# A change to a kernel

A Trainium2 kernel in raw Bass. Each change is traced through the code before it is run; then its result is given, and at the end why.

## The inputs

From the reference program:

~~~python
D_MODEL = 1024
BATCH = 1
SEQ = 1024
DEPTH = 1
HEAD_DIM = 64
NSA_HEADS = 8
NSA_KV_HEADS = 2
NSA_GROUP = NSA_HEADS // NSA_KV_HEADS
CMP_LEN = 32
CMP_STRIDE = 16
CMP_HIDDEN = 256
SEL_BLOCK = 64
SEL_TOPN = 16
NSA_WINDOW = 512
SEL_QBLK = 64
FORCE_SCORE = 1e4
DIL_PAIRS = ((128, 1), (512, 4), (2048, 16))
N_DIL_GROUPS = 3
DIL_HEADS_PER_GROUP = 4
DIL_HEADS = N_DIL_GROUPS * DIL_HEADS_PER_GROUP
QBLK = 128
NUM_BUCKETS = 32
REL_MAX_DIST = 2048
N_BIAS_HEADS = NSA_HEADS + DIL_HEADS
N_EXPERT_GROUPS = 4
EXPERTS_PER_GROUP = 8
N_EXPERTS = N_EXPERT_GROUPS * EXPERTS_PER_GROUP
TOPK_IN_GROUP = 2
D_EXPERT = 512
MOE_ROW_BLOCK = 256
RMS_EPS = 1e-6
NSA_Q_W = NSA_HEADS * HEAD_DIM
NSA_KV_W = 3 * 2 * NSA_KV_HEADS * HEAD_DIM
NSA_GATE_W = 3 * NSA_HEADS
DIL_QKV_W = 3 * DIL_HEADS * HEAD_DIM
MERGE_W = 2 * D_MODEL
IN_W = NSA_Q_W + NSA_KV_W + NSA_GATE_W + DIL_QKV_W + MERGE_W
NSA_OUT_W = NSA_HEADS * HEAD_DIM
DIL_OUT_W = DIL_HEADS_PER_GROUP * HEAD_DIM
def setup_inputs(seed: int = 0) -> dict:
    key = jax.random.key(seed)
    ks = jax.random.split(key, 24)
    def nrm(k, shape, s):
        return jax.random.normal(k, shape, jnp.float32) * s
    return {
        "x": nrm(ks[0], (BATCH, SEQ, D_MODEL), 1.0),
        "c": nrm(ks[1], (BATCH, D_MODEL), 1.0),
        "rel_bias": nrm(ks[2], (NUM_BUCKETS, N_BIAS_HEADS), 0.2),
        "ada_w": nrm(ks[3], (DEPTH, D_MODEL, 6 * D_MODEL), D_MODEL ** -0.5),
        "ada_b": nrm(ks[4], (DEPTH, 6 * D_MODEL), 0.01),
        "norm1": 1.0 + nrm(ks[5], (DEPTH, D_MODEL), 0.02),
        "norm2": 1.0 + nrm(ks[6], (DEPTH, D_MODEL), 0.02),
        "w_in": nrm(ks[7], (DEPTH, D_MODEL, IN_W), D_MODEL ** -0.5),
        "cmp_pos": nrm(ks[8], (DEPTH, 2, CMP_LEN, HEAD_DIM), 0.1),
        "cmp_w1": nrm(ks[9], (DEPTH, 2, CMP_LEN * HEAD_DIM, CMP_HIDDEN), (CMP_LEN * HEAD_DIM) ** -0.5),
        "cmp_w2": nrm(ks[10], (DEPTH, 2, CMP_HIDDEN, HEAD_DIM), CMP_HIDDEN ** -0.5),
        "w_up_nsa": nrm(ks[11], (DEPTH, NSA_OUT_W, D_MODEL), NSA_OUT_W ** -0.5),
        "w_up_dil": nrm(ks[12], (DEPTH, DIL_OUT_W, D_MODEL), DIL_OUT_W ** -0.5),
        "w_o": nrm(ks[13], (DEPTH, D_MODEL, D_MODEL), D_MODEL ** -0.5),
        "router_wg": nrm(ks[14], (DEPTH, D_MODEL, N_EXPERT_GROUPS), D_MODEL ** -0.5),
        "router_bg": nrm(ks[15], (DEPTH, N_EXPERT_GROUPS), 0.01),
        "router_we": nrm(ks[16], (DEPTH, D_MODEL, N_EXPERTS), D_MODEL ** -0.5),
        "router_be": nrm(ks[17], (DEPTH, N_EXPERTS), 0.01),
        "exp_w1": nrm(ks[18], (DEPTH, N_EXPERTS, D_MODEL, D_EXPERT), D_MODEL ** -0.5),
        "exp_w3": nrm(ks[19], (DEPTH, N_EXPERTS, D_MODEL, D_EXPERT), D_MODEL ** -0.5),
        "exp_w2": nrm(ks[20], (DEPTH, N_EXPERTS, D_EXPERT, D_MODEL), D_EXPERT ** -0.5),
        "norm_f": 1.0 + nrm(ks[21], (D_MODEL,), 0.02),
    }
def setup_inputs(seed=0):
    import zlib
    import numpy as np
    out = dict(_drawn_inputs(seed))
    spreads = {}
    factors = {'norm1': 2.962,
     'router_bg': 60.8,
     'router_be': 13.49,
     'norm_f': 7.519,
     'norm2': 2.945,
     'cmp_pos': 3.398}
    for name, (base, spread) in spreads.items():
        noise = np.random.default_rng([zlib.crc32(name.encode()), seed]).standard_normal(out[name].shape)
        drawn = base * np.exp(spread * noise) if base else spread * noise
        out[name] = __import__('jax').numpy.asarray(drawn.astype(out[name].dtype))
    for name, factor in factors.items():
        out[name] = (out[name] * factor).astype(out[name].dtype)
    return out
~~~

## The kernel

This version passes the check below. Parts that the changes do not touch are left out, as marked.

~~~python
from contextlib import ExitStack
import numpy as np
import concourse.bass as bass
from concourse import mybir
ALU = mybir.AluOpType
ACT = mybir.ActivationFunctionType
F32 = mybir.dt.float32
I32 = mybir.dt.int32
U32 = mybir.dt.uint32
AX = mybir.AxisListType.X
P = 128
BANK = 512
D = 1024
KD = D // P
S = 1024
NT = S // P
DH = 64
NSA_H, NSA_KV = 8, 2
DIL_G, DIL_H = 3, 4
# ... lines 20 to 23 left out
CMP_LEN, CMP_STRIDE, CMP_HID = 32, 16, 256
NC = (S - CMP_LEN) // CMP_STRIDE + 1
LP = CMP_LEN // 2
DIL = ((128, 1), (512, 4), (2048, 16))
NG, EPG, NE = 4, 8, 32
DE = 512
KE = DE // P
# ... lines 31 to 45 left out
R_Q, R_CK, R_CV, R_SK, R_WK, R_DQ = 0, 512, 640, 768, 896, 1024
# ... lines 47 to 57 left out
K_W = 705
# ... lines 59 to 62 left out
def shape_constants():
    small = np.zeros((P, K_W), np.float32)
# ... lines 65 to 105 left out
    def inc(self, instruction):
        instruction.then_inc(self.sem, 1)
        self.n += 1
        return self.n
    def wait(self, engine):
        engine.wait_ge(self.sem, self.n)
class Core:
# ... lines 113 to 118 left out
        self.psum = ctx.enter_context(nc.psum_tensor("psum", [P, 8, BANK], F32))
# ... lines 120 to 134 left out
        self.d_xn = dram("d_xn", (S, D))
        self.d_sum = dram("d_sum", (S, D))
        self.d_mod = dram("d_mod", (2, D))
    def sbuf(self, ctx, name, shape, dt=F32):
        return ctx.enter_context(self.nc.sbuf_tensor("sb_" + name, shape, dt))
# ... lines 140 to 147 left out
    def clear_semaphores(self, numbers):
        with self.nc.Block() as block:
            @block.gpsimd
            def _(pool):
                first = min(numbers)
                while first <= max(numbers):
# ... lines 154 to 156 left out
                    pool.sem_clear(range(first, last + 1))
                    first = min([n for n in numbers if n > last], default=last + 1)
def idle_products(pe, k, bank, n):
    for _ in range(n):
# ... lines 161 to 416 left out
def stage_projections(k, hT, vS, vD, gates, room, kc, vc, spare, ahead):
    nc = k.nc
    with ExitStack() as mem:
# ... lines 420 to 464 left out
        bank = lambda g, i: (7 * g + i) % 8
# ... lines 466 to 494 left out
        def _(pool):
# ... lines 496 to 501 left out
            for kv in range(2):
                pool.wait_ge(s_store[kv], 16 * (CMP_PAIR + 1))
                src = k.d_qk[R_CK + P * kv:R_CK + P * (kv + 1), :].rearrange("(h d) t -> d h t", d=DH)
                pool.dma_start(kT2[0:DH, kv], src).then_inc(s_kT, 16)
                pool.dma_start(kT2[DH:P, kv, :, 0:S - 1], src[:, :, 1:S]).then_inc(s_kT, 16)
            pool.wait_ge(s_kT, 64)
            for kv in range(2):
                for lp in range(LP):
                    src = kT2[:, kv, :, 2 * lp:2 * lp + CMP_STRIDE * (NC - 1) + 1:CMP_STRIDE]
                    dst = blk[:, kv, lp, :].rearrange("p (h c) -> p h c", h=NSA_KV)
                    col = 72 + LP * kv + lp
                    pool.tensor_scalar(dst, src, k.vecT[:, col:col + 1], None, ALU.add).then_inc(s_blk, 1)
# ... lines 514 to 519 left out
        def _(act):
            for g, (col, col2, row, scale) in enumerate(pairs):
# ... lines 522 to 524 left out
                act.activation(m1, k.psum[:, bank(g, M1), :], ACT.Copy, scale=scale).then_inc(s_m1, 1)
# ... lines 526 to 733 left out
        return next(s for s, mine in enumerate(self.chunks) if mine[-1][0] >= c)
    def of(self, s, engine):
        return [(c, part) for c, part in self.chunks[s] if self.engine[c] == engine]
def stage_nsa(k, vS, gates, kc, vc, o_nsa, q, ahead, turned):
    assert S // 64 <= 16
    nc = k.nc
    with ExitStack() as mem:
# ... lines 741 to 752 left out
        small = sb("small", [P, 2, 3, 6])
# ... lines 754 to 758 left out
        CMP, SEL, WIN = 0, 1, 2
        order = lambda i: range(NT) if i % 2 == 0 else reversed(range(NT))
# ... lines 761 to 763 left out
        width = lambda t, kind: NC if kind == CMP else P * ntiles(t, kind)
# ... lines 765 to 768 left out
        before = [sum(2 * len(kinds) for _, _, kinds in steps[:s]) for s in range(NS + 1)]
# ... lines 770 to 773 left out
        def bias(s, n, x):
            i, t, kinds = steps[s]
# ... lines 776 to 792 left out
        def _(pe):
            pe.wait_ge(s_keys, 64)
            for s in range(NS + 2):
                if s < NS:
                    i, t, kinds = steps[s]
# ... lines 798 to 816 left out
                if 0 <= v < NS:
                    kinds = steps[v][2]
# ... lines 819 to 828 left out
                if 0 <= v < NS:
                    i, t, kinds = steps[v]
                    if v % 2 == 0 and v >= 2:
                        pe.wait_ge(s_fin, v // 2)
                    for c, part in turns.chunks[v]:
                        pe.wait_ge(s_copied[turns.engine[c]], turns.count[c])
                        for pos, (x, n, j) in enumerate(part):
                            kind = kinds[n]
# ... lines 837 to 846 left out
        def _(act):
# ... lines 848 to 853 left out
            for s in range(NS + 1):
                mine = turns.of(s - 1, 0) if s >= 1 else []
                if s < NS:
                    i, t, kinds = steps[s]
# ... lines 858 to 869 left out
        def _(dve):
            dve.wait_ge(s_clear, 4)
            for s in range(NS + 3):
# ... lines 873 to 891 left out
                if s < NS:
                    i, t, kinds = steps[s]
                    if s % (2 * NT) == 0:
                        dve.wait_ge(s_b[i % 2], 96 * (i // 2 + 1))
                    for x in range(2):
                        for n, kind in enumerate(kinds):
                            no, w, off = soft_no(s, n, x), width(t, kind), offset(t, kind)
                            dve.wait_ge(s_scores, score_no(s, len(kinds) - 1, x))
# ... lines 900 to 902 left out
                            src = k.psum[:, 2 * x:2 * x + 2, :].rearrange("p a b -> p (a b)")[:, off:off + w]
# ... lines 904 to 926 left out
def stage_dilated(k, vD, spare, turned, hold):
    nc = k.nc
    with ExitStack() as mem:
# ... lines 930 to 949 left out
        def ntiles(s, m):
            n, slot = steps[s]
# ... lines 952 to 955 left out
        def score_keys(s, m, half):
            n, slot = steps[s]
            slot = slot + m
# ... lines 959 to 1001 left out
        def _(pe):
            for s in range(NS + 2):
                if s < NS:
                    n, slot = steps[s]
# ... lines 1006 to 1028 left out
                if 0 <= v < NS:
                    n, slot = steps[v]
# ... lines 1031 to 1046 left out
        def _(act):
# ... lines 1048 to 1053 left out
            for s in range(NS + 1):
                mine = turns.of(s - 1, 0) if s >= 1 else []
                if s < NS:
                    n, slot = steps[s]
# ... lines 1058 to 1068 left out
        def _(dve):
            for s in range(NS + 3):
                v = s - 3
                if 0 <= v:
                    n, slot = steps[v]
# ... lines 1074 to 1077 left out
                if s < NS:
                    n, slot = steps[s]
                    if slot == 0:
                        dve.wait_ge(s_in[n] if n else k.s_set0, 48)
                    for x in range(2):
                        for m in range(2):
# ... lines 1084 to 1088 left out
                            dve.tensor_tensor_reduce(probs[s % 3][x][:, 2 * P * m:2 * P * m + w],
                                                     k.psum[:, 2 * (s % 2) + x, 2 * P * m:2 * P * m + w],
                                                     score_bias(s, m, x), -1.0, FLOOR, ALU.add, ALU.min,
                                                     stage[n][:, slot + m, x, DH + 1:DH + 2]).then_inc(s_biased, 1)
# ... lines 1093 to 1098 left out
class Hold:
    def __init__(self, k, ctx):
        self.all = k.front[:, 6 * S:6 * S + 2 * 2 * KD * P + 2 * 6 * P]
        W, N = 2 * KD * P, 4 * P
        self.wm = [self.all[:, W * s:W * (s + 1)].rearrange("p (g k c) -> p g k c", g=2, k=KD) for s in range(2)]
        self.wn = [self.all[:, 2 * W + N * s:2 * W + N * (s + 1)].rearrange("p (k c) -> p k c", k=4) for s in range(2)]
        first = 2 * W + 2 * N
# ... lines 1106 to 1119 left out
def stage_merge(k, hT, oT, o_nsa, room, mT, g1row, g2row, w_o, hold, s_wo):
    nc = k.nc
    with ExitStack() as mem:
        k.stage = mem
        sb = lambda n, s, d=F32: k.sbuf(mem, "g_" + n, s, d)
        HB, HK = BANK // 2, KD // 2
# ... lines 1126 to 1156 left out
        bank = lambda c, i: (7 * c + i) % 4
# ... lines 1158 to 1188 left out
        def _(dve):
# ... lines 1190 to 1205 left out
            def add(c, i, dst, src):
                dve.wait_ge(s_done, done(c, i))
                dve.tensor_tensor(dst, k.psum[:, bank(c, i), :], src, ALU.add).then_inc(s_used, 1)
# ... lines 1209 to 1229 left out
            def join_group(g):
                wide = w[:, g].unsqueeze(3).to_broadcast([P, NT, DIL_H, DH])
# ... lines 1232 to 1332 left out
        def _(act):
# ... lines 1334 to 1339 left out
            for c in range(KD):
# ... lines 1341 to 1343 left out
                act.copy(m1, k.psum[:, bank(c, M1), :]).then_inc(s_m1, 1)
# ... lines 1345 to 1352 left out
        def _(pe):
            def turn(ns):
                for n in ns:
# ... lines 1356 to 1360 left out
                    for q in range(4):
                        t = 4 * tg + q
                        src = o_nsa[:, t, c * P:(c + 1) * P] if c < 4 else \
                            o_dil[:, t].rearrange("p h d -> p (h d)")[:, (c - 4) * P:(c - 3) * P]
                        mm = pe.transpose(k.psum[:, 4 + n % 4, q * P:(q + 1) * P], src, k.ident)
                    mm.then_inc(s_tr, 1)
            def product(c, i, wt, x):
# ... lines 1368 to 1371 left out
                for kk in range(HK):
                    mm = pe.matmul(k.psum[:, bank(c, i), :], wt[:, kk, :], x[:, kk, :], start=(kk == 0), stop=(kk == HK - 1))
                mm.then_inc(s_done, 1)
            def ups(c, half):
                t = slice(half * BANK, (half + 1) * BANK)
# ... lines 1377 to 1401 left out
            for c in range(KD + 1):
# ... lines 1403 to 1420 left out
                    product(c, M7, sums[:, 2], tok[2])
                if c >= 1:
                    ups(c - 1, 1)
                if c < KD:
                    pe.wait_ge(s_tok, 4)
# ... lines 1426 to 1432 stand in the diff
RING = 10
SPARE = RING - 2
# ... lines 1435 to 1446 stand in the diff
    with ExitStack() as mem:
        k.stage = mem
        sb = lambda n, s, d=F32: k.sbuf(mem, "h_" + n, s, d)
        xn = [room[:, i * D:(i + 1) * D] for i in range(2)]
        x2T = [room[:, (2 + i) * D:(3 + i) * D].rearrange("p (k t) -> p k t", k=KD) for i in range(2)]
        tmp = [room[:, 4 * D + i * BANK:4 * D + (i + 1) * BANK] for i in range(2)]
        HK, NPAIR = KD // 2, NT // 2
# ... lines 1454 to 1456 left out
        wide = lambda at: k.front[:, at:at + HK * BANK].rearrange("p (k n) -> p k n", k=HK)
        t1, t2 = wide(2 * 4 * D), wide(2 * 4 * D + HK * BANK)
# ... lines 1459 to 1467 left out
        bank = lambda u, i: (7 * u + i) % 4
# ... lines 1469 to 1473 left out
        small = room[:, 6 * D:]
# ... lines 1475 to 1477 left out
        def scratch(*shape):
            n = 1
            for d in shape:
                n *= d
            flat = small[:, at[0]:at[0] + n]
            at[0] += n
            assert at[0] <= small.shape[1]
            names = " ".join(f"a{i}" for i in range(len(shape)))
            sizes = {f"a{i}": d for i, d in enumerate(shape)}
            return flat.rearrange(f"p ({names}) -> p {names}", **sizes) if len(shape) > 1 else flat
        wrs = scratch(KD, NG + NE)
        rbs = scratch(NG + NE)
        logits = scratch(NT, NG + NE)
        gmax, se, pg, gm_, dv, ev, es, er = (scratch(NT) for _ in range(8))
        dl, el, eq, cand, one, gmask = (scratch(NT, NG) for _ in range(6))
        lem = scratch(NT, NE)
        top = scratch(NT, 8)
        ef = scratch(NT, 2)
        both = scratch(NT + 1, NE)
        key, diag, above, hotr = (scratch(NE) for _ in range(4))
        ssa, ssb, part, var, std, rstd = (scratch(NT) for _ in range(6))
# ... lines 1499 to 1516 left out
        def _(sp):
# ... lines 1518 to 1520 left out
            for i, w in enumerate((k.exp_w1, k.exp_w3)):
                sp.dma_start(*expert_matrix(w, slice(0, 1), k.front[:, 4 * D * i:4 * D * (i + 1)], False)
# ... lines 1523 to 1530 left out
            for p, t in enumerate(TILE):
                sp.wait_ge(s_x, max(added(p, 0), added(p, 1)))
                sp.dma_start(k.d_sum[t * P:(t + 1) * P, :], x2[:, t, :]).then_inc(s_sum if t else s_sum0, 16)
                sp.wait_ge(s_xn, p + 1)
                sp.dma_start(k.d_xn[t * P:(t + 1) * P, :], xn[p % 2]).then_inc(s_store[p % 2], 16)
            sp.wait_ge(s_done, done(NPAIR - 1, M3))
            sp.dma_start(*expert_matrix(k.exp_w2, slice(0, 1), k.front[:, 4 * D * 2:4 * D * 3], True)).then_inc(k.s_first[2], 16)
# ... lines 1538 to 1647 left out
        def _(dve):
            const = lambda c, n: k.const[:, c:c + n]
            v = Count(s_v)
            tt, red, ts, stt = dve.tensor_tensor, dve.tensor_reduce, dve.tensor_scalar, dve.scalar_tensor_tensor
# ... lines 1652 to 1665 left out
            def add(u, i, dst, src):
                dve.wait_ge(s_done, done(u, i))
                tt(dst, k.psum[:, bank(u, i), :], src, ALU.add).then_inc(s_used, 1)
# ... lines 1669 to 1688 left out
            def root(t):
                col = slice(t, t + 1)
                dve.wait_ge(s_ss, 2 * t + 1)
                ts(part[:, col], ssa[:, col], 1.0 / D, EPS, ALU.mult, ALU.add).then_inc(s_part, 1)
                dve.wait_ge(s_ss, 2 * t + 2)
                dve.wait_ge(s_part, t + 1)
                stt(var[:, col], ssb[:, col], 1.0 / D, part[:, col], ALU.mult, ALU.add).then_inc(s_var, 1)
# ... lines 1696 to 1702 left out
            def choose(lo, hi):
# ... lines 1704 to 1708 left out
                v.inc(ts(eq[:, r], dl[:, r], 0.0, -4.0, ALU.is_equal, ALU.mult)); v.wait(dve)
# ... lines 1710 to 1714 left out
                v.inc(ts(gmask[:, r], one[:, r], -MASKED, MASKED, ALU.mult, ALU.add)); v.wait(dve)
# ... lines 1716 to 1794 left out
            v.inc(ts(es, ev, 1.0, None, ALU.add)); v.wait(dve)
# ... lines 1796 to 1802 left out
            rank, keyc = chosen.rank[e], chosen.keyc[e]
# ... lines 1804 to 1807 left out
            v.inc(ts(above[e], key[e], keyc, None, ALU.is_gt)); v.wait(dve)
            v.inc(red(rank, above[e], AX, ALU.add)); v.wait(dve)
            ts(hotr[e], k.const[e, K_E32:K_E32 + NE], rank, None, ALU.is_equal).then_inc(s_hotr, 1)
# ... lines 1811 to 1818 left out
        def _(act):
# ... lines 1820 to 1846 left out
            for u in range(NPAIR + 1):
# ... lines 1848 to 1855 left out
                if u < NPAIR:
# ... lines 1857 to 1859 left out
                    act.copy(m1, k.psum[:, bank(u, M1), :]).then_inc(s_m1, 1)
# ... lines 1861 to 1876 left out
class Chosen:
    def __init__(self, k, ctx, rows):
# ... lines 1879 to 1892 left out
        self.off, self.cap, self.delta, self.oend = (cols[:, i:i + 1] for i in range(4))
        self.rank, self.keyc, self.row0 = part(1), part(1), part(NT)
        self.rowhot0 = rows[:, 1, :].rearrange("p (t r) -> p t r", t=NT)
        self.be_i = k.sbuf(ctx, "be_i", [1, NE], I32)
def stage_moe(k, rows, chosen, g2row):
    nc = k.nc
    with ExitStack() as mem:
# ... lines 1900 to 1904 left out
        xg = [sb(f"xg{i}", [P, D]) for i in range(2)]
        xT = [sb(f"xT{i}", [P, KD, P]) for i in range(2)]
        sg = [sb(f"sg{i}", [P, 2, P]) for i in range(2)]
        hT = sb("hT", [P, KE, P])
        ys = [sb(f"ys{i}", [P, D]) for i in range(2)]
        g2half = sb("g2half", [P, BANK])
        warm = sb("warm", [P, 1])
        idx_big = sb("idx_big", [P, NBIG + NOVER], I32)
        idx_small = sb("idx_small", [P, NE - NBIG], I32)
        idx_first = sb("idx_first", [P, 1], I32)
        idx_over = sb("idx_over", [P, 1], I32)
        w_big, w_small, w_over = sb("w_big", [P, NBIG + NOVER]), sb("w_small", [P, NE - NBIG]), sb("w_over", [P, 1])
# ... lines 1917 to 1919 left out
        gate_w = lambda slot: ring[slot].rearrange("p (k n) -> p k n", k=KD)
        down_w = lambda slot: ring[slot].rearrange("p (c n) -> p c n", c=KE)
        spare = rows[:, 2:, :].rearrange("p a b -> p (a b)")
        at = [0]
        def scratch(*shape):
            n = 1
            for d in shape:
                n *= d
            flat = spare[:, at[0]:at[0] + n]
            at[0] += n
            assert at[0] <= (NT - 2) * D
            names = " ".join(f"a{i}" for i in range(len(shape)))
            sizes = {f"a{i}": d for i, d in enumerate(shape)}
            return flat.rearrange(f"p ({names}) -> p {names}", **sizes) if len(shape) > 1 else flat
        hot, wts, be_i = chosen.hot, chosen.wts, chosen.be_i
        diag = scratch(4, NE)
        perexp = ys[1][:, 0:4 * NE].rearrange("p (q e) -> p q e", q=4)
        moving = ys[1][:, 4 * NE:(4 + 3 * NT) * NE].rearrange("p (a b) -> p a b", a=3)
        late, moved, base = (moving[:, i, :].rearrange("p (t e) -> p t e", t=NT) for i in range(3))
        pick = scratch(2, NT, NE)
        dest, quot, unit, row = (scratch(2, NT) for _ in range(4))
        rowhot = ys[0][:, :].rearrange("p (j r) -> p j r", j=2 * NT)
        here, inunit = scratch(2 * NT, UNITS), scratch(2 * NT, 2, UNITS)
# ... lines 1943 to 1949 stand in the diff
        (s_v, s_table0, s_idx0, s_nover, s_start, s_diag, s_perexp, s_rowhot, s_onehots, s_slots, s_idx, s_be, s_nf) = (k.sem("m_" + n) for n in (
            "dve", "first_table", "first_slots", "overs", "over_starts", "expert_diag", "expert_rows", "row_onehots", "slot_onehots", "slots_ps", "slots", "blocks", "norm_f"))
        s_w = [k.sem(f"m_w{i}") for i in range(RING)]
        s_g = [k.sem(f"m_gathered{i}") for i in range(2)]
        s_st, s_zeroed = k.sem("m_summed"), k.sem("m_zeroed")
        (s_turned, s_xT, s_gu, s_silu, s_hid, s_y, s_ys, s_g2) = (k.sem("m_" + n) for n in (
            "turned", "xT", "gate_up", "silu", "hidden", "y", "ys", "g2half"))
        (s_ow, s_og, s_ocopy, s_ot, s_oxT, s_ogu, s_osilu, s_ohid, s_oy, s_oys, s_ost, s_odone) = (k.sem("m_over_" + n) for n in (
            "w", "gathered", "copied", "turned", "xT", "gate_up", "silu", "hidden", "y", "ys", "summed", "done"))
        s_all = k.sem("m_all_summed")
        s_ya = [k.sem(f"m_rows{t}") for t in range(NT)]
        s_fs = k.sem("m_final")
        s_ss, s_var, s_std, s_rstd, s_fin = (k.sem("m_" + n) for n in (
            "ss", "var", "std", "rstd", "fin"))
        s_passed = k.sem("m_pool_passed")
# ... lines 1965 to 1971 stand in the diff
        ROWS0 = UNITS * CAPS
        gathers = lambda b: 16 * (b // 2 + 1)
        nf = ring[4][:, 0:D]
        def extra(eng):
            eng.wait_ge(s_be, 1)
            return eng.value_load(no_i[0:1, 0:1], min_val=0, max_val=NOVER)
        @block.sync
        def _(sp):
            for b in range(1, NE):
                e = sp.value_load(be_i[0:1, order[b]:order[b] + 1], min_val=0, max_val=NE - 1)
                for i, w in enumerate((k.exp_w1, k.exp_w3, k.exp_w2)):
# ... lines 1983 to 1992 left out
                    sp.dma_start(*expert_matrix(w, bass.ds(e, 1), ring[slot_of(b, i)], i == 2)).then_inc(s_w[slot_of(b, i)], 16)
            sp.wait_ge(s_y, NE)
            n = extra(sp)
            with sp.If(n > 0):
                with sp.Fori(0, NOVER) as i:
                    with sp.If(i < n):
                        e = sp.value_load(bo_i[0:1, bass.ds(i, 1)], min_val=0, max_val=NE - 1)
                        sp.wait_ge(s_oy, i + 1)
                        for j, w in enumerate((k.exp_w1, k.exp_w3, k.exp_w2)):
                            sp.dma_start(*expert_matrix(w, bass.ds(e, 1), ring[j], j == 2)).then_inc(s_ow, 16)
            sp.dma_start(nf, k.norm_f.partition_broadcast(P)).then_inc(s_nf, 16)
            sp.wait_ge(s_all, 1)
            for t in range(0, NT, 2):
                sp.dma_start(ya[t], k.d_sum[t * P:(t + 1) * P, :]).then_inc(s_ya[t], 16)
# ... lines 2007 to 2011 left out
        def _(pool):
            halves = k.d_xn.rearrange("s (h d) -> (s h) d", h=2)
            sums = k.d_sum.rearrange("s (h d) -> (s h) d", h=2)
            pool.memset(xg[0][:, :], 0.0).then_inc(s_zeroed, 1)
# ... lines 2016 to 2018 left out
            pool.indirect_dma_start(xg[0][:, :], None, k.d_xn, bass.IndirectOffsetOnAxis(ap=idx_first[:, 0:1], axis=0),
                                    bounds_check=S - 1, oob_is_err=False).then_inc(s_g[0], 16)
            pool.memset(xg[1][:, :], 0.0).then_inc(s_zeroed, 1)
            pool.wait_ge(s_zeroed, 2)
            pool.wait_ge(s_idx, 1)
            def add(b):
                r = order[b]
                pool.wait_ge(s_ys, b + 1)
                if b >= 1:
                    pool.wait_ge(s_st, 16 * b)
                settle(pool, s_passed)
                if isbig[b]:
                    pool.indirect_dma_start(k.d_sum, bass.IndirectOffsetOnAxis(ap=idx_big[:, r:r + 1], axis=0),
                                            ys[b % 2][:, :], None, bounds_check=S - 1, oob_is_err=False, compute_op=ALU.add
                                            ).then_inc(s_st, 16)
                else:
                    pool.indirect_dma_start(sums, bass.IndirectOffsetOnAxis(ap=idx_small[:, r - NBIG:r - NBIG + 1], axis=0),
                                            ys[b % 2][:, 0:BANK], None, bounds_check=2 * (S - 1 + 1) - 1, oob_is_err=False,
                                            compute_op=ALU.add).then_inc(s_st, 16)
            for b in range(1, NE):
                if b >= 2:
                    pool.wait_ge(s_turned, b - 1)
                settle(pool, s_passed)
                r = order[b]
                if isbig[b]:
                    pool.indirect_dma_start(xg[b % 2][:, :], None, k.d_xn,
                                            bass.IndirectOffsetOnAxis(ap=idx_big[:, r:r + 1], axis=0),
                                            bounds_check=S - 1, oob_is_err=False).then_inc(s_g[b % 2], 16)
                else:
                    pool.indirect_dma_start(xg[b % 2][:, 0:BANK], None, halves,
                                            bass.IndirectOffsetOnAxis(ap=idx_small[:, r - NBIG:r - NBIG + 1], axis=0),
                                            bounds_check=2 * S - 1, oob_is_err=False).then_inc(s_g[b % 2], 16)
                if b == 1:
                    pool.wait_ge(s_idx, 2)
                if b >= 3:
# ... lines 2054 to 2060 left out
            with pool.If(n > 0):
                with pool.Fori(0, NOVER) as i:
                    with pool.If(i < n):
                        pool.wait_ge(s_ot, i + 1)
                        pool.wait_ge(s_oys, i + 1)
                        pool.tensor_copy(idx_over[:, :], idx_big[:, bass.ds(i + NBIG, 1)]).then_inc(s_ocopy, 1)
                        pool.tensor_copy(w_over[:, :], w_big[:, bass.ds(i + NBIG, 1)]).then_inc(s_ocopy, 1)
                        pool.wait_ge(s_ocopy, 2 * i + 2)
                        settle(pool, s_passed)
                        pool.indirect_dma_start(xg[0][:, :], None, k.d_xn,
                                                bass.IndirectOffsetOnAxis(ap=idx_over[:, 0:1], axis=0),
                                                bounds_check=S - 1, oob_is_err=False).then_inc(s_og, 16)
                        pool.wait_ge(s_oys, i + 2)
                        settle(pool, s_passed)
                        pool.indirect_dma_start(k.d_sum, bass.IndirectOffsetOnAxis(ap=idx_over[:, 0:1], axis=0),
                                                ys[0][:, :], None, bounds_check=S - 1, oob_is_err=False, compute_op=ALU.add
                                                ).then_inc(s_ost, 16)
                        pool.wait_ge(s_ost, 16 * i + 16)
                        pool.sem_inc(s_odone, 1)
            pool.sem_inc(s_all, 1)
        @block.scalar
# ... lines 2082 to 2088 stand in the diff
                last.then_inc(done, 1)
            act.wait_ge(s_turned, 1)
            modulate(xT[0], width[0], s_xT, range(4))
            modulate(xT[0], width[0], s_xT, range(4, KD))
            for b in range(NE):
                for half in range(2):
# ... lines 2095 to 2097 left out
                    gate = k.psum[:, half, 0:4 * width[b]].rearrange("p (c g n) -> p c g n", c=2, g=2)[:, :, 0, :]
                    act.activation(sg[half][:, :, 0:width[b]], gate, ACT.Silu).then_inc(s_silu, 1)
                    if half == (0 if b else 1) and b + 1 < NE:
                        act.wait_ge(s_turned, b + 2)
                        modulate(xT[(b + 1) % 2], width[b + 1], s_xT)
            n = extra(act)
            with act.If(n > 0):
                with act.Fori(0, NOVER) as i:
                    with act.If(i < n):
                        act.wait_ge(s_ot, i + 2)
                        modulate(xT[0], CAPB, s_oxT)
# ... lines 2109 to 2114 left out
            for t in range(1, NT, 2):
                act.dma_start(ya[t], k.d_sum[t * P:(t + 1) * P, :]).then_inc(s_ya[t], 16)
# ... lines 2117 to 2119 left out
            for t in range(NT):
# ... lines 2121 to 2123 left out
                act.activation(ys[t % 2][:, :], ya[t], ACT.Square, accum_out=ss[:, t:t + 1]).then_inc(s_ss, 1)
# ... lines 2125 to 2130 left out
        def _(dve):
            const = lambda c, n: k.const[:, c:c + n]
            v = Count(s_v)
            tt, red, ts, stt = dve.tensor_tensor, dve.tensor_reduce, dve.tensor_scalar, dve.scalar_tensor_tensor
            e = slice(0, NE)
            off, cap, delta, oend = (a[e] for a in (chosen.off, chosen.cap, chosen.delta, chosen.oend))
            prior = k.psum[:, 7, 0:NT * NE].rearrange("p (t e) -> p t e", t=NT)
# ... lines 2138 to 2147 stand in the diff
            dve.wait_ge(s_table0, 1)
            v.inc(ts(pad0, k.psum[:, 3, 0:1], 0.0, const(K_PAD, 1), ALU.is_equal, ALU.mult)); v.wait(dve)
            v.inc(stt(real0, k.psum[:, 3, 0:1], -1.0, pad0, ALU.add, ALU.add)); v.wait(dve)
            dve.tensor_copy(idx_first[:, :], real0).then_inc(s_idx0, 1)
            dve.wait_ge(s_start, 1)
            v.inc(stt(delta, k.psum[e, 1, 0:1], float(P), off, ALU.mult, ALU.subtract))
            v.inc(tt(oend, k.psum[e, 1, 0:1], nover[e], ALU.add)); v.wait(dve)
            v.inc(ts(delta, delta, cap, float(ROWS0), ALU.subtract, ALU.add)); v.wait(dve)
# ... lines 2156 to 2167 left out
            v.inc(ts(quot, dest, 1.0 / CAPS, 0.5 / CAPS - 0.5, ALU.mult, ALU.add)); v.wait(dve)
            v.inc(ts(unit, quot, ROUND, None, ALU.add)); v.wait(dve)
            v.inc(ts(unit, unit, ROUND, None, ALU.subtract)); v.wait(dve)
            v.inc(stt(row, unit, -float(CAPS), dest, ALU.mult, ALU.add))
            def units(at, inside, first, n):
                v.inc(tt(at, unit.rearrange("p j t -> p (j t)").unsqueeze(2).to_broadcast([P, 2 * NT, n]),
                         const(K_I128 + first, n).unsqueeze(1).to_broadcast([P, 2 * NT, n]), ALU.is_equal)); v.wait(dve)
                for j in range(2):
                    mine = slice(NT * j, NT * (j + 1))
# ... lines 2177 to 2182 left out
            halves = (slice(0, CAPS), slice(CAPS, P))
            pairs = lambda src, half: src[halves[half]].rearrange("p (b two) -> p b two", two=2)[:, :, half]
            def tokens(bank, first, n):
                v.inc(ts(pad[:, first:first + n], k.psum[:, bank, 0:n], 0.0, const(K_PAD, 1), ALU.is_equal, ALU.mult))
                v.wait(dve)
                v.inc(stt(real[:, first:first + n], k.psum[:, bank, 0:n], -1.0, pad[:, first:first + n], ALU.add, ALU.add))
# ... lines 2189 to 2191 left out
            tt(rowhot, row.rearrange("p j t -> p (j t)").unsqueeze(2).to_broadcast([P, 2 * NT, CAPS]),
               const(K_I128, CAPS).unsqueeze(1).to_broadcast([P, 2 * NT, CAPS]), ALU.is_equal).then_inc(s_rowhot, 1)
# ... lines 2194 to 2197 left out
            for half in range(2):
                v.inc(dve.tensor_copy(idx_big[halves[half], 0:NBIG], pairs(real[:, 0:2 * NBIG], half)))
            v.wait(dve)
            ts(idx_small[:, :], real[:, 2 * NBIG:UNITS], 2.0, const(K_HALF, 1), ALU.mult, ALU.add).then_inc(s_idx, 1)
            for half in range(2):
                v.inc(dve.tensor_copy(w_big[halves[half], 0:NBIG], pairs(k.psum[:, 4, UNITS:UNITS + 2 * NBIG], half)))
            v.wait(dve)
            dve.tensor_copy(w_small[:, :], k.psum[:, 4, UNITS + 2 * NBIG:2 * UNITS]).then_inc(s_idx, 1)
            def hidden(b):
                for half in range(2):
# ... lines 2208 to 2210 left out
                    up = k.psum[:, half, 0:4 * width[b]].rearrange("p (c g n) -> p c g n", c=2, g=2)[:, :, 1, :]
                    tt(hT[:, 2 * half:2 * half + 2, 0:width[b]], up, sg[half][:, :, 0:width[b]], ALU.mult
# ... lines 2213 to 2216 left out
            for half in range(2):
                v.inc(dve.tensor_copy(idx_big[halves[half], NBIG:], pairs(real[:, UNITS:], half)))
                v.inc(dve.tensor_copy(w_big[halves[half], NBIG:], pairs(k.psum[:, 7, 2 * NOVER:4 * NOVER], half)))
# ... lines 2220 to 2224 left out
            v.inc(ts(bo_i[:, :], bo[0:1], float(NE - 1), None, ALU.min)); v.wait(dve)
            dve.tensor_copy(no_i[:, :], perexp[0:1, 3, NE - 1:NE]).then_inc(s_be, 1)
            dve.wait_ge(s_be, 1)
            for half in range(2):
                part = slice(CAPS * half, CAPS * (half + 1))
                dve.tensor_copy(g2half[part, :], g2row[part, BANK * half:BANK * (half + 1)]).then_inc(s_g2, 1)
            dve.wait_ge(s_g2, 2)
            for b in range(NE):
                if b >= 1:
                    hidden(b)
                dve.wait_ge(s_y, b + 1)
                if b >= 2:
# ... lines 2237 to 2244 stand in the diff
            dve.sem_inc(s_oys, 1)
            dve.wait_ge(s_st, 16 * NE)
            n = extra(dve)
            with dve.If(n > 0):
                with dve.Fori(0, NOVER) as i:
                    with dve.If(i < n):
# ... lines 2251 to 2257 left out
                        stt(ys[0][:, :], k.psum[:, 4:6, :].rearrange("p a b -> p (a b)"), w_over[:, 0:1], g2row[:, :],
                            ALU.mult, ALU.mult).then_inc(s_oys, 1)
            dve.wait_ge(s_nf, 16)
            def variance(t):
                dve.wait_ge(s_ss, t + 1)
                ts(var[:, t:t + 1], ss[:, t:t + 1], 1.0 / D, EPS, ALU.mult, ALU.add).then_inc(s_var, 1)
            variance(0)
            for t in range(NT):
                if 1 <= t and t + 1 < NT:
                    variance(t + 1)
                col = slice(t, t + 1)
# ... lines 2269 to 2271 left out
                stt(ya[t], ya[t], rstd[:, col], nf, ALU.mult, ALU.mult).then_inc(s_fin, 1)
# ... lines 2273 to 2275 left out
        def _(pe):
# ... lines 2277 to 2281 left out
            pe.matmul(k.psum[0:NE, 1, 0:1], k.const[0:NE, K_TRI:K_TRI + NE], nover[0:NE], start=True, stop=True
# ... lines 2283 to 2287 left out
            def tables(some, inside, n):
                pe.wait_ge(s_onehots, some + 1)
                for j in range(2 * NT):
                    for half in range(2):
                        mm = pe.matmul(k.psum[CAPS * half:CAPS * (half + 1), (4, 7)[some], 0:2 * n], rowhot[:, j, :],
                                       inside[:, j, :, :].rearrange("p a b -> p (a b)"),
# ... lines 2294 to 2300 stand in the diff
                tr.then_inc(done, 1)
            def gate_up(c, w, x, views, rest=None):
                for which in range(2):
                    col = (2 * (c % 2) + which) * w
                    for kk in range(KD):
                        if kk == KD // 2 and which == 0 and rest:
# ... lines 2307 to 2319 stand in the diff
            pe.wait_ge(s_idx0, 1)
            pe.wait_ge(s_g[0], 16)
            turn(xg[0], width[0], s_turned)
            pe.wait_ge(s_rowhot, 1)
            tables(0, inunit, UNITS)
            for b in range(NE):
                views = [gate_w(slot_of(b, 0)), gate_w(slot_of(b, 1))]
# ... lines 2327 to 2333 left out
                for c in range(KE):
                    if c % 2 == 0 and b >= 1:
                        pe.wait_ge(s_hid, 2 * (b - 1) + c // 2 + 1)
                    mm = gate_up(c, width[b], xT[b % 2], views, 2 if b == 0 and c == 0 else None)
                    if c == 1:
                        mm.then_inc(s_gu, 1)
                        if 1 <= b and b + 1 < NE:
                            pe.wait_ge(s_g[(b + 1) % 2], gathers(b + 1))
                            turn(xg[(b + 1) % 2], width[b + 1], s_turned)
                mm.then_inc(s_gu, 1)
                if b == 0:
                    tables(1, inunit_o, 2 * NOVER)
                    pe.wait_ge(s_g[1], gathers(1))
                    turn(xg[1], width[1], s_turned)
                if b >= 2:
                    pe.wait_ge(s_ys, b - 1)
# ... lines 2350 to 2356 left out
                for c in range(KE):
                    if c % 2 == 0:
                        pe.wait_ge(s_hid, 2 * b + c // 2 + 1)
                    mm = down(c, width[b], 4 + 2 * (b % 2), down_w(slot_of(b, 2)))
# ... lines 2361 to 2363 left out
            pe.wait_ge(s_ys, NE)
            n = extra(pe)
            with pe.If(n > 0):
                with pe.Fori(0, NOVER) as i:
                    with pe.If(i < n):
                        pe.wait_ge(s_og, 16 * i + 16)
                        turn(xg[0], CAPB, s_ot)
                        pe.wait_ge(s_oxT, i + 1)
                        pe.wait_ge(s_ow, 48 * i + 48)
                        for c in range(KE):
                            mm = gate_up(c, CAPB, xT[0], [gate_w(0), gate_w(1)])
# ... lines 2375 to 2377 left out
                        for c in range(KE):
                            mm = down(c, CAPB, 4, down_w(2))
                        mm.then_inc(s_oy, 1)
def build(nc, args):
    with ExitStack() as ctx:
# ... lines 2383 to 2388 left out
        rows = k.sbuf(ctx, "rows", [P, KD, S])
# ... lines 2390 to 2393 left out
        g2row = k.sbuf(ctx, "g2row", [P, D])
        with ExitStack() as mix:
            oT = k.front[:, 0:6 * S].rearrange("p (a b) -> p a b", a=6)
# ... lines 2397 to 2413 left out
            mT = k.sbuf(mix, "mT", [P, KD, S])
            g1row = k.sbuf(mix, "g1row", [P, D])
            w_o = k.sbuf(mix, "w_o_sb", [P, KD, D])
            stage_merge(k, rows, oT, o_nsa, room, mT, g1row, g2row, w_o, hold, s_wo)
# ... lines 2418 to 2436 left out
~~~

## The check

Each version is built for the chip and then run in the instruction-level simulator with its race detector on. The run must end, and the outputs must be finite and agree with the reference within bounds. A version can fail by a data race, a semaphore race, a deadlock, NaN or inf, wrong values, a read of memory that it has not written, or a refusal by the build. The simulator fills memory that was never written with NaN and refuses most reads of bytes that still belong to an earlier tile.

## Change 1, to the kernel above

~~~diff
--- before.py
+++ after.py
@@ -1426,7 +1426,8 @@
                     product(c, M4, wm[:, 1, HK:], tok[3])
                     pe.wait_ge(s_sums, 4 * c + 4)
                     product(c, M3, sums[:, 3], quarter(1, 1))
-NBIG, CAPB, CAPS = 13, P, P // 2
+NWIDE, NBIG, CAPB, CAPS = 7, 13, P, P // 2
+CAPW, CAPM = 112, 80
 NOVER = 19
 UNITS = 2 * NBIG + (NE - NBIG)
 NUNITS = UNITS + 2 * NOVER
@@ -1435,12 +1436,14 @@
 ROUND = 12582912.0
 PAD = 4 * S
 def block_order():
-    big, small = iter(range(NBIG)), iter(range(NBIG, NE))
-    kinds = (1, 1, 0, 1, 0, 1, 0, 0) + 3 * (1, 0, 0, 1, 0, 1, 0, 0)
-    return [next(big) if kind else next(small) for kind in kinds]
+    kinds = (1, 2, 0, 1, 0, 2, 0, 0) + 2 * (1, 0, 0, 2, 0, 1, 0, 0) + (2, 0, 0, 1, 0, 2, 0, 0)
+    ranks = (iter(range(NBIG, NE)), iter((0, *range(NWIDE, NBIG))), iter(range(1, NWIDE)))
+    return [next(ranks[kind]) for kind in kinds]
+def capacity(rank):
+    return CAPS if rank >= NBIG else CAPM if rank >= NWIDE or rank == 0 else CAPW
 def expert_matrix(w, e, slot, is_down):
     if is_down:
-        return slot.rearrange("p (c n) -> p c n", c=KE), w[0, e].rearrange("e (k p) n -> p (e k) n", p=P)
+        return slot.rearrange("p (k n) -> p k n", k=KE // 2), w[0, e].rearrange("e (k p q) n -> p (e k) (q n)", p=P, q=2)
     return slot.rearrange("p (h c) -> p h c", h=2), w[0, e].rearrange("e (h p q) n -> p (e h) (q n)", h=2, p=P)
 def stage_out(k, mT, g1row, w_o, x2, chosen, s_wo, room):
     nc = k.nc
@@ -1943,7 +1946,7 @@
         here_o, inunit_o = scratch(2 * NT, 2 * NOVER), sb("inunit_o", [P, 2 * NT, 2, 2 * NOVER])[:, :, :, :]
         pad, real = sb("pad", [P, NUNITS])[:, :], sb("real", [P, NUNITS])[:, :]
         pad0, real0 = scratch(1), scratch(1)
-        cntc, excess, where, big, nover = (scratch(1) for _ in range(5))
+        cntc, excess, where, big, wide, first, nover = (scratch(1) for _ in range(7))
         over = scratch(NT)
         oended = moving[:, :, :].rearrange("p a b -> p (a b)")[:, 0:NOVER * NE].rearrange("p (o e) -> p o e", e=NE)
         bo = sb("bo", [P, NOVER])[:, :]
@@ -1965,7 +1968,7 @@
         block = k.block(mem)
         order = block_order()
         isbig = [r < NBIG for r in order]
-        width = [CAPB if b else CAPS for b in isbig]
+        width = [capacity(r) for r in order]
         slot_of = lambda b, i: (3 * b + i) % RING
         loads = lambda b, i: 16 * ((3 * b + i) // RING + (0 if (3 * b + i) % RING < AHEAD else 1))
         ya = [ring[t // 4][:, (t % 4) * D:(t % 4 + 1) * D] for t in range(NT)]
@@ -2082,7 +2085,7 @@
         def _(act):
             def modulate(dst, w, done, some=range(KD)):
                 for kk in some:
-                    src = (k.psum[:, 2 + kk // 4, (kk % 4) * P:(kk % 4 + 1) * P] if w == CAPB else
+                    src = (k.psum[:, 2 + kk // 4, (kk % 4) * P:(kk % 4) * P + w] if w > CAPS else
                            k.psum[:, 2, (kk % 4) * P + CAPS * (kk // 4):(kk % 4) * P + CAPS * (kk // 4 + 1)])
                     last = act.activation(dst[:, kk, 0:w], src, ACT.Identity, scale=k.rowmod[:, 0, kk:kk + 1],
                                           bias=k.rowmod[:, 1, kk:kk + 1])
@@ -2138,10 +2141,13 @@
             spread = lambda q: perexp[:, q, :].unsqueeze(1).to_broadcast([P, NT, NE])
             rank, keyc = chosen.rank[e], chosen.keyc[e]
             v.inc(ts(cntc[e], keyc, k.const[e, K_KEYC:K_KEYC + 1], 1.0 / NE, ALU.add, ALU.mult))
-            v.inc(ts(big[e], rank, float(NBIG), float(CAPS), ALU.is_lt, ALU.mult))
+            v.inc(ts(big[e], rank, float(NBIG), float(CAPM - CAPS), ALU.is_lt, ALU.mult))
+            v.inc(ts(wide[e], rank, float(NWIDE), float(CAPW - CAPM), ALU.is_lt, ALU.mult))
+            v.inc(ts(first[e], rank, 1.0, float(CAPM - CAPW), ALU.is_lt, ALU.mult))
             v.inc(ts(where[e], rank, float(NBIG), None, ALU.min)); v.wait(dve)
-            v.inc(ts(cap, big[e], float(CAPS), None, ALU.add))
+            v.inc(stt(wide[e], wide[e], float(CAPS), first[e], ALU.add, ALU.add))
             v.inc(ts(off, rank, where[e], float(CAPS), ALU.add, ALU.mult)); v.wait(dve)
+            v.inc(tt(cap, big[e], wide[e], ALU.add)); v.wait(dve)
             v.inc(tt(excess[e], cntc[e], cap, ALU.subtract)); v.wait(dve)
             v.inc(ts(over[e], k.const[e, K_M128:K_M128 + NT], excess[e], None, ALU.is_lt)); v.wait(dve)
             red(nover[e], over[e], AX, ALU.add).then_inc(s_nover, 1)
@@ -2237,8 +2243,9 @@
                     dve.wait_ge(s_st, 16 * (b - 1))
                 y = 4 + 2 * (b % 2)
                 if isbig[b]:
-                    stt(ys[b % 2][:, :], k.psum[:, y:y + 2, :].rearrange("p a b -> p (a b)"), w_big[:, order[b]:order[b] + 1],
-                        g2row[:, :], ALU.mult, ALU.mult).then_inc(s_ys, 1)
+                    some = slice(0, width[b])
+                    stt(ys[b % 2][some, :], k.psum[some, y:y + 2, :].rearrange("p a b -> p (a b)"),
+                        w_big[some, order[b]:order[b] + 1], g2row[some, :], ALU.mult, ALU.mult).then_inc(s_ys, 1)
                 else:
                     stt(ys[b % 2][:, 0:BANK], k.psum[:, y, :], w_small[:, order[b] - NBIG:order[b] - NBIG + 1],
                         g2half[:, :], ALU.mult, ALU.mult).then_inc(s_ys, 1)
@@ -2294,7 +2301,7 @@
                                        start=(j == 0), stop=(j == 2 * NT - 1))
                 mm.then_inc(s_slots, 1)
             def turn(src, w, done):
-                for kk in range(KD if w == CAPB else KD // 2):
+                for kk in range(KD if w > CAPS else KD // 2):
                     first = kk // 4 * BANK + kk % 4
                     tr = pe.transpose(k.psum[:, 2 + kk // 4, (kk % 4) * P:(kk % 4 + 1) * P],
                                       src[:, first:first + 4 * (P - 1) + 1:4], k.ident)
@@ -2307,13 +2314,14 @@
                             pe.wait_ge(s_xT, rest)
                         for h in range(2):
                             part = slice(CAPS * h, CAPS * (h + 1))
+                            first = c // 2 * 2 * P + c % 2 + 2 * CAPS * h
                             mm = pe.matmul(k.psum[part, c // 2, col:col + w],
-                                           views[which][:, kk, c * P + CAPS * h:c * P + CAPS * (h + 1)], x[:, kk, 0:w],
+                                           views[which][:, kk, first:first + 2 * CAPS - 1:2], x[:, kk, 0:w],
                                            start=(kk == 0), stop=(kk == KD - 1))
                 return mm
             def down(c, w, bank, view):
                 for h in range(2):
-                    out = k.psum[:, bank + h, :] if w == CAPB else k.psum[w * h:w * (h + 1), bank, :]
+                    out = k.psum[0:w, bank + h, :] if w > CAPS else k.psum[w * h:w * (h + 1), bank, :]
                     mm = pe.matmul(out, hT[:, c, 0:w], view[:, c, h * BANK:(h + 1) * BANK],
                                    start=(c == 0), stop=(c == KE - 1))
                 return mm
~~~

### Trace

1. The hunks in order.
- Constants: `NWIDE` 7, `CAPW` 112, `CAPM` 80.
- `block_order` gets a third kind; `capacity(rank)` is new.
- `expert_matrix`, down branch: both access patterns of the `exp_w2` load change.
- Scratch: two more columns, `wide` and `first`.
- `width` becomes 64, 80 or 112 per block.
- `modulate`: reads `w` columns of PSUM banks 2 and 3.
- DVE: `cap` is built from `big`, `wide`, `first`.
- DVE: the big-block `stt` writes only partitions `0:width[b]` of `ys`.
- `turn`: the test becomes `w > CAPS`.
- `gate_up`: the stationary columns are taken with step 2.
- `down`: the output is `psum[0:w, bank + h, :]`.

2. `block_order`. Kind 1 occurs 2 + 2·2 + 1 = 7 times, and its iterator holds 0, 7..12, seven ranks. Kind 2 occurs 2 + 2·1 + 2 = 6 times for ranks 1..6. Kind 0 occurs 4 + 10 + 5 = 19 times for ranks 13..31. No iterator runs dry. The order starts 0, 1, 13, 7, 14, 2, so `width` starts 80, 112, 64, 80, 64, 112. The big/small pattern equals the old one.

3. The down load. Does the destination match the source? The slot holds `4 * D` = 4096 floats per partition; `k=KE // 2` gives [128, 2, 2048]. The source has 512 rows = k·128·2, so k = 2 and `(q n)` = 2048, two adjacent rows, contiguous. The shapes agree. `down_w` views the slot as c = 2k + q, so partition p of chunk c holds hidden row 256·(c//2) + 2p + c%2.

4. `gate_up` against that layout. `first = c // 2 * 256 + c % 2 + 128 * h`, slice length 127 with step 2, 64 columns. Output partition 64h + j holds hidden 256·(c//2) + c%2 + 2·(64h + j), the row of step 3. For c = 3, h = 1: first = 385, last column 511, slice end 512, inside the 512 columns. The strided stationary operand is fp32 with a step along the free dimension only; its partitions still come from dim 0. In the block loop `col + w` peaks at 3·112 + 112 = 448, within one bank, and the readers' `0:4 * width[b]` views follow the same packing.

5. `cap`. Rank 0: big 16, wide 32 + 64 − 32 = 64, cap 80. Ranks 1..6: 16 + 96 = 112. Ranks 7..12: 16 + 64 = 80. Ranks 13 and up: 64. All equal `capacity`. `wide[e]` and `first[e]` are written by `ts` ahead of the `v.wait(dve)` on the `where` line; the `stt` on `wide` is covered by the wait on the `off` line, and `cap` has its own wait. The two new scratch columns lie in `rows[:, 2:, :]`, and are written before they are read.

6. Overflow count. Is `NOVER` = 19 still enough? At most 2048 assignments exist, and each overflow block takes 128. An expert at rank r needs more than its capacity to overflow: seven at 81 and six at 113 cost 567 + 678 = 1245; the remaining 803 buy further blocks at 65 each for small ranks, but ranks from 1 on are sorted by count, so ranks 1..12 must hold at least as much. That allows 13 + 12 = 25 blocks in the worst case, above 19, where the old capacities gave 13·129 = 1677 plus 5, 18, or 20 and fewer by other splits. With these inputs many experts would have to exceed capacity at once; the mean count is 64, so this is possible but data-dependent, and `max_val=NOVER` is the bound.

7. `turn` and `modulate`. For w = 80 or 112 all eight transposes write 128 columns each of banks 2 and 3; `modulate` reads the first w and writes `xT[:, kk, 0:w]`, which `gate_up` reads as `x[:, kk, 0:w]`. The overflow path passes `CAPB` = 128 > 64 and takes the wide branch. `xg` is zeroed by `memset` on all partitions.

8. `down`. `hT[:, c, 0:w]` has w columns, so the output covers partitions 0..w−1, starting at 0. The `stt` reads PSUM on the same partitions, and its SBUF inputs `w_big[some]` and `g2row[some]` start at partition 0, legal for VectorE.

9. The narrowed `ys` write against the scatter. `add(b)` still passes `ys[b % 2][:, :]`, all 128 partitions by 1024 columns, as the source. Who has written partitions w..127 before the first read?
- `ys[0]`: `rowhot = ys[0][:, :]` viewed as 16 × 64 = 1024 columns, written whole by `tt(rowhot, ...)` on all partitions. For b = 0 rows 80..127 hold one-hot values, finite and written.
- `ys[1]`: `perexp` covers columns 0..127 and `moving` columns 128..895, since (4 + 24)·32 = 896. No printed line writes columns 896..1023 before the block loop.
- b = 1 is rank 1, big, width 112. The `stt` writes partitions 0..111 only. Partitions 112..127, columns 896..1023 of `ys[1]` stay unwritten by any printed instruction; before the change the `stt` filled all 128 partitions.
- `add(1)` names those bytes in its source pattern after `pool.wait_ge(s_ys, 2)`.

10. Do those rows move? A token with position ≥ cap is sent to an overflow slot through `delta`, so slots 112..127 of rank 1 are empty, the table gives 0, and `tokens` sets the index to the `K_PAD` constant minus 1, meant to exceed `bounds_check=S - 1`. With `oob_is_err=False` such rows add nothing to `d_sum`, so no NaN reaches the output. The lines that use `late` and `moved` are left out. Whether a skipped row's source counts as read, the Trainium skill does not say. The instruction's source operand nevertheless spans all 128 partitions, and 16 × 128 floats of it were never written under the name `ys1`; they hold nothing or bytes of an earlier stage's tensor. Later small odd blocks write only `0:BANK`, and big odd blocks reach at most partition 111, so every later big odd `add` has the same hole.

11. Ordering. No increment or wait is added or removed except inside `Count`, whose waits follow `self.n`. The stale rows of `ys[0]` were written by DVE before its `s_ys` increments, with waits in between, so the DMA's read of them is ordered. No race appears.

12. Weighing. Layout, capacities, PSUM ranges and semaphores close in steps 2 to 8 and 11. The overflow bound of step 6 is only possible and depends on the data. The hole of steps 9 and 10 is present on every schedule, at the second scatter: the source pattern `ys[1][:, :]` includes partitions 112..127, columns 896..1023, which no printed line writes. It is harmless only if the source rows of out-of-bounds indices are not read. The forecast is a refusal of that read of unwritten memory in `add(1)`.

Verdict before the run: it reads memory that it has not written, or goes out of bounds (chance of passing: 42 in 100).

### Result

The version read memory that it had not written, or went out of bounds.

~~~text
RuntimeError: Attempt to read data for sbuf tensor sb_m_ys1 (id: 100) accessed memory that's potentially conflicting with
  - sb_h_s2 (line 139, 
~~~

## Trying a fix

Steps 9, 10 and 12 already found this fault. The refused tensor `sb_m_ys1` is `ys[1]`; `sb_h_s2` is an earlier stage's tensor, and line 139 belongs to it, before the message is cut. The scatter in `add(b)` needs the same rows as the narrowed `stt`.

~~~diff
--- before.py
+++ after.py
@@ -2032,6 +2032,6 @@
                 settle(pool, s_passed)
                 if isbig[b]:
-                    pool.indirect_dma_start(k.d_sum, bass.IndirectOffsetOnAxis(ap=idx_big[:, r:r + 1], axis=0),
-                                            ys[b % 2][:, :], None, bounds_check=S - 1, oob_is_err=False, compute_op=ALU.add
+                    pool.indirect_dma_start(k.d_sum, bass.IndirectOffsetOnAxis(ap=idx_big[0:width[b], r:r + 1], axis=0),
+                                            ys[b % 2][0:width[b], :], None, bounds_check=S - 1, oob_is_err=False, compute_op=ALU.add
                                             ).then_inc(s_st, 16)
                 else:
~~~

The scatter now names 80 or 112 rows, all 1024 columns of which the same block's `stt` wrote before `s_ys`. The index column shrinks equally, and slots at or beyond `cap` should hold only padding. The semaphore increment stays 16, so the waits on `s_st` hold, and the overflow path still writes and scatters 128 rows. What remains is whether `NOVER` = 19 suffices for these inputs, and whether left-out lines assume a capacity of 128; a pass is likely. Chance of passing: 83 in 100.

The patched version passed the check.

The run confirms that cutting the source and its index column to `width[b]` rows is enough, and that no second fault followed; it was not run on a chip. It cures the fault: the scatter reads rows just written, with no wait added and none of the change given up. That slots at or beyond `cap` hold only padding rests on left-out lines; the pass agrees with it for these inputs. No further printed place needs mending, since the overflow scatter of `ys[0]` follows a full-width `stt`. The pass shows `NOVER` = 19 sufficing for these inputs alone.

## Why change 1 failed

The deciding rule comes from the message and the check: most reads of bytes that still belong to an earlier tile are refused, and here the whole source pattern is held to that rule, whatever the indices later drop. Before the change the big-block `stt` wrote all 128 partitions of `ys[b % 2]` ahead of each big scatter. Harm on a chip is unsettled: the extra rows are likely dropped through `bounds_check=S - 1`, but `K_PAD` is left out.

The trace in hindsight. Step 9 decided it, and the result settles step 10's doubt: the simulator checks those source rows. Step 10's "every later big odd `add` has the same hole" holds. For b = 3, 13, 21 and 27, of width 80, rows 80..111 were already written at b = 1, so the unwritten bytes stay the same. Step 10's harmless output rested on left-out lines. Step 12's "which no printed line writes" is too wide: the final `act.activation(ys[t % 2][:, :], ya[t], ACT.Square, ...)` writes those bytes, but only after the block loop. Step 6's 20 for the old capacities has no split behind it. The patched version keeps `NOVER` = 19 and passed, so step 6's overflow did not occur for these inputs; other inputs were not run.

To carry over. When a change narrows what an instruction writes into a tile, check every later reader of that tile, indirect DMA sources included, for a pattern that reaches past the narrowed write, and list who wrote the remaining bytes under that tile's name before that read.
